# A change to a kernel

A Trainium2 kernel in raw Bass. Each change is traced through the code before it is run; then its result is given, and at the end why.

## The inputs

From the reference program:

~~~python
D_MODEL = 1024
BATCH = 1
SEQ = 256
DEPTH = 2
NSA_HEADS = 8
NSA_KV_GROUPS = 2
NSA_HPG = NSA_HEADS // NSA_KV_GROUPS
NSA_HEAD_DIM = 64
NSA_WIDTH = NSA_HEADS * NSA_HEAD_DIM
NSA_KV_WIDTH = NSA_KV_GROUPS * NSA_HEAD_DIM
NSA_N_KV = 6
CMP_BLOCK = 32
CMP_STRIDE = 16
SEL_BLOCK = 64
SEL_TOP_N = 16
WINDOW = 512
NSA_QBLOCK = 64
POOL_WINDOWS = (2, 4, 8, 16)
POOL_GROUPS = len(POOL_WINDOWS)
POOL_WIDTH = D_MODEL - NSA_WIDTH
POOL_GROUP_DIM = POOL_WIDTH // POOL_GROUPS
A_IN = NSA_WIDTH + NSA_N_KV * NSA_KV_WIDTH + 3 * NSA_HEADS + POOL_WIDTH
GLA_HEADS = 4
GLA_KEY_WIDTH = D_MODEL // 2
GLA_VAL_WIDTH = D_MODEL
GLA_DK = GLA_KEY_WIDTH // GLA_HEADS
GLA_DV = GLA_VAL_WIDTH // GLA_HEADS
GLA_GATE_RANK = 16
GLA_TAU = 16.0
GLA_CHUNK = 64
C_IN = 2 * GLA_KEY_WIDTH + 2 * GLA_VAL_WIDTH + GLA_GATE_RANK
D_FF = 4 * D_MODEL
N_EVEN = (DEPTH + 1) // 2
N_ODD = DEPTH // 2
ALPHA = (2 * DEPTH) ** 0.25
BETA = (8 * DEPTH) ** -0.25
LN_EPS = 1e-5
MASK_VALUE = -1e30
DEPTH_2 = 1
def setup_inputs(seed=0):
    out = dict(first_inputs(seed))
    for name, value in second_inputs(seed + 1).items():
        if name != "x":
            out[name + "_2"] = value
    return out
def setup_inputs(seed=0):
    import zlib
    import numpy as np
    out = dict(_drawn_inputs(seed))
    spreads = {}
    factors = {'a_cmp_pos': 8.0,
     'a_cmp_b1': 21.903,
     'c_gate_b': 5.487,
     'dn_norm_g_2': 2.846,
     'sgu_ln_g_2': 6.026,
     'sgu_ln_b_2': 37.303,
     'spatial_b_2': 2.9,
     'router_group_b_2': 6.204,
     'router_expert_b_2': 32.968,
     'ln2_b_2': 2.858}
    for name, (base, spread) in spreads.items():
        noise = np.random.default_rng([zlib.crc32(name.encode()), seed]).standard_normal(out[name].shape)
        drawn = base * np.exp(spread * noise) if base else spread * noise
        out[name] = __import__('jax').numpy.asarray(drawn.astype(out[name].dtype))
    for name, factor in factors.items():
        out[name] = (out[name] * factor).astype(out[name].dtype)
    return out
~~~

## The kernel

This version passes the check below. Parts that the changes do not touch are left out, as marked.

~~~python
from contextlib import ExitStack
import concourse.bass as bass
from concourse import mybir
ALU = mybir.AluOpType
ACT = mybir.ActivationFunctionType
AX = mybir.AxisListType
F32 = mybir.dt.float32
BF16 = mybir.dt.bfloat16
F32R = mybir.dt.float32r
P = 128
T = 256
TT = T // P
D = 1024
KT = D // P
BANK = 512
# ... lines 16 to 24 left out
NORM_EPS = 1e-6
NEG = -1e30
NCMP = (T - 32) // 16 + 1
# ... lines 28 to 33 stand in the diff
        return ap.broadcast_to(shape)
    with ExitStack() as ctx:
        def sb(name, shape, dt=F32):
            return ctx.enter_context(nc.sbuf_tensor(name, shape, dt))
        sems = {}
        def S(name):
            if name not in sems:
                sems[name] = ctx.enter_context(nc.semaphore(name))
            return sems[name]
        PS = ctx.enter_context(nc.psum_tensor("PS", [P, 8, BANK], F32))
# ... lines 44 to 46 left out
        xt = sb("xt", [P, TT, D])
        x_hi = sb("x_hi", [P, KT, T], F32R)
        x_lo = sb("x_lo", [P, KT, T], F32R)
        o_hi = sb("o_hi", [P, KT, T], F32R)
        o_lo = sb("o_lo", [P, KT, T], F32R)
        res = sb("res", [P, TT, D])
        gb = sb("gb", [P, 2, D])
        ident = sb("ident", [P, P])
        identb = sb("identb", [P, P], BF16)
        maskb = sb("maskb", [P, P], BF16)
        ones = sb("ones", [P, P])
        tri = sb("tri", [P, P])
        tril = sb("tril", [P, P])
        blk = sb("blk", [P, P])
        lvl = sb("lvl", [P, LEVELS, P], BF16)
        lvl0 = sb("lvl0", [P, P])
        cmk = sb("cmk", [P, TT, 16])
        cma = sb("cma", [P, TT, 16])
        hmask = sb("hmask", [P, 4])
        vec = sb("vec", [P, P])
        cw = sb("cw", [P, P])
# ... lines 68 to 75 left out
        st = sb("st", [P, 96])
        AR = sb("AR", [P, 15500])
        cst = sb("cst", [P, 4])
        def carve(off, *dims, p=P):
            n = 1
            for d in dims:
                n *= d
            v = AR[0:p, off:off + n]
            if len(dims) == 1:
                return v
            names = "abcd"[:len(dims)]
            kw = {names[i]: dims[i] for i in range(len(dims) - 1)}
            return v.rearrange(f"p ({' '.join(names)}) -> p {' '.join(names)}", **kw)
# ... lines 89 to 113 left out
        a_rc = carve(9056, 4, T)
# ... lines 115 to 127 left out
        c_la, c_t1 = carve(5120, TT, 512), carve(6144, TT, 512)
# ... lines 129 to 131 left out
        c_rs = carve(8192, 4, T)
# ... lines 133 to 136 left out
        s_q, s_k, s_v = carve(0, 4, T), carve(1024, 4, T), carve(2048, 4, T)
        s_o = s_q
        s_z = res[:].rearrange("p t (k n) -> p (t k) n", n=T)
        DB = 3072
        s_D, s_DT, s_qd, s_B, s_Ti, s_R, s_Y, s_Kb, s_Kd, s_Vb, s_Bl = (carve(DB + i * 1024, TT, 4, P) for i in range(11))
        s_A, s_QK, s_U, s_WT = s_D, s_DT, s_Y, s_Bl
        s_S = carve(DB + 11 * 1024, 2, 4, P)
# ... lines 144 to 150 stand in the diff
        u_u, u_v = carve(4096, TT, D), carve(6144, TT, D)
        u_wT, u_w = carve(8192, 8, P), carve(9216, 8, P)
        s_vn = sb("s_vn", [P, 4, P])
# ... lines 154 to 156 left out
        e_cb = carve(0, NEXP, T)
        e_cT = carve(4096, T, p=NEXP)
# ... lines 159 to 164 left out
        def cols(pre, src, c0, n, first=0):
# ... lines 166 to 168 left out
        def rowsof(pre, src, r0, n, first=0):
# ... lines 170 to 183 left out
        def mlp_stream(l):
            w1, w2 = A["mlp_w1"][l], A["mlp_w2"][l]
# ... lines 186 to 200 left out
        for hb in range(2):
# ... lines 202 to 234 left out
        use, used = {}, [0] * 8
        cmp_used = []
        reached = [0]
        pieces_for = {}
        def claim(pe, name, bank):
            n = used[bank]
            used[bank] += 1
            use[name] = bank, n
            if n:
                pe.wait_ge(S(f"evac{bank}"), n)
            return PS[:, bank, :]
        def close(ins, name, chunk=None):
            bank, n = use[name]
            ins.then_inc(S(f"full{bank}"), 1)
            pieces_for[name] = reached[0]
            if chunk is not None:
                release[chunk] = f"full{bank}", n + 1
# ... lines 252 to 255 left out
        def evacuated(ins, name):
            ins.then_inc(S(f"evac{use[name][0]}"), 1)
        def read_out(eng, name):
            bank, n = use[name]
            eng.wait_ge(S(f"evac{bank}"), n + 1)
        turn = [0]
        def nxt(lo=0, hi=8):
            turn[0] += 1
            return lo + turn[0] % (hi - lo)
        block = ctx.enter_context(nc.Block())
        @block.tensor
        def _(pe):
            passed = [0]
            mm = nc.tensor.matmul
            def spent(ins, chunk):
                passed[0] += 1
                ins.then_inc(S("w_spent"), 1)
                release[chunk] = "w_spent", passed[0]
            def take(chunk):
                m = part[chunk]
                reached[0] = m + 1
                pe.wait_ge(S("pieces_split"), m + 1)
                return m % PARTS
            def products(out, a_hi, a_lo, b_hi, b_lo, first, last):
# ... lines 280 to 293 stand in the diff
                wh, wl = colview(w_hi, n), colview(w_lo, n)
                ps = claim(pe, chunk, nxt(lo, hi))
                for t in range(TT):
                    for k in range(KT):
                        c = slice(t * P, (t + 1) * P)
                        ins = products(ps[:, t * W:(t + 1) * W], x_hi[:, k, c], x_lo[:, k, c], wh[:, k, :], wl[:, k, :], k == 0, k == KT - 1)
                close(ins, chunk, chunk)
            def by_rows(chunk, k0, pre, first, last):
                n = take(chunk)
                wh, wl = rowview(w_hi, n), rowview(w_lo, n)
                for t in range(TT):
                    for half in range(2):
                        if first:
                            claim(pe, (pre, t, half), 2 * t + half)
                        for k in range(2):
                            c, b = slice(t * P, (t + 1) * P), slice(half * BANK, (half + 1) * BANK)
# ... lines 310 to 313 left out
                if not last:
                    spent(ins, chunk)
            def with_x(ps, w, t=None):
                for i, x in enumerate((x_hi, x_lo)):
                    for k in range(KT):
                        if t is None:
                            ins = mm(ps, w[:, k, :], x[:, k, :].bitcast(F32), start=i + k == 0, stop=i * k == KT - 1)
                        else:
                            ins = mm(ps, x[:, k, t * P:(t + 1) * P].bitcast(F32), w[:, k, :], start=i + k == 0, stop=i * k == KT - 1)
                return ins
            def transposes(src, pre, lo=0, hi=8):
                for j in range(4):
                    ps = claim(pe, (pre, j), nxt(lo, hi))
                    for k in (2 * j, 2 * j + 1):
                        for t in range(TT):
                            o = (k - 2 * j) * T + t * P
# ... lines 330 to 350 stand in the diff
                wh, wl = colview(w_hi, n), colview(w_lo, n)
                ps = claim(pe, ("ak", i), nxt())
                for k in range(KT):
                    ins = products(ps[:, 0:T], wh[:, k, 0:P], wl[:, k, 0:P], x_hi[:, k, :], x_lo[:, k, :], k == 0, k == KT - 1)
                close(ins, ("ak", i))
                ps = claim(pe, ("av", i), nxt())
                for t in range(TT):
                    for k in range(KT):
                        c = slice(t * P, (t + 1) * P)
                        ins = products(ps[:, t * P:(t + 1) * P], x_hi[:, k, c], x_lo[:, k, c], wh[:, k, P:W], wl[:, k, P:W], k == 0, k == KT - 1)
# ... lines 361 to 458 left out
            pe.wait_ge(S("o_split"), TT + 2)
            for i in range(2, 4):
# ... lines 461 to 481 stand in the diff
                ps = claim(pe, ("gz", t), nxt())
                ins = mm(ps, c_a[:, t * P:(t + 1) * P], gw2, start=True, stop=True)
                close(ins, ("gz", t))
            for i in range(2):
                by_feature(("gk", i))
            for t in range(TT):
                read_out(pe, ("gz", t))
                ps = claim(pe, ("gb", t), nxt())
                for h in range(4):
                    ins = mm(ps[:, h * P:(h + 1) * P], c_la[:, t, h * P:(h + 1) * P], tri[:], start=True, stop=True)
# ... lines 492 to 494 left out
            for i in range(4):
                by_feature(("gr", i))
# ... lines 497 to 533 left out
            for j in range(2):
                read_out(pe, ("go", 2 * j + 1))
                ps = claim(pe, ("gn", j), nxt())
# ... lines 537 to 539 left out
                close(ins, ("gn", j))
            for i in range(4):
                pe.wait_ge(S("o_split"), TT + 2 + i + 1)
# ... lines 543 to 553 stand in the diff
                mm(ps[:, t * 8:t * 8 + 8], tri[:], s_sc[:, 1, t, :], start=True, stop=True)
            for t in range(TT):
# ... lines 556 to 562 stand in the diff
                    pe.wait_ge(S("qk_squares"), 4 * hb + j + 1)
                    ps = claim(pe, ("qn", hb, j), nxt())
                    ins = mm(ps, ones[:], s_sq[:, j % 2].rearrange("p a b -> p (a b)"), start=True, stop=True)
                    close(ins, ("qn", hb, j))
                if hb == 0:
                    by_feature(("z", 0))
# ... lines 569 to 573 left out
                pe.wait_ge(S("qk_normed"), 4 * hb + 4)
                pe.wait_ge(S("qkv_done"), 6 * hb + 6)
                for t in range(TT):
                    for what, rhs in (("kk", s_k), ("kq", s_q)):
# ... lines 578 to 657 left out
                for j in range(2):
                    pe.wait_ge(S("dn_squares"), 2 * hb + j + 1)
# ... lines 660 to 679 left out
            for t in range(TT):
                pe.wait_ge(S("sgu_v"), t + 1)
                for j in range(2):
                    ps = claim(pe, ("sp", t, j), nxt())
                    for g in range(4):
                        ins = mm(ps[:, g * P:(g + 1) * P], u_wT[:, 4 * j + g, :], u_v[:, t, (4 * j + g) * P:(4 * j + g + 1) * P], start=True, stop=True)
                    close(ins, ("sp", t, j))
            for t in range(TT):
                for j in range(2):
                    read_out(pe, ("sp", t, j))
            transposes(u_u, "gT")
            pe.wait_ge(S("o_split"), TT + 2 + 4 + 4 + 4)
            for i in range(4):
                by_feature(("yg", i), o_hi, o_lo)
            for i in range(4):
# ... lines 695 to 705 stand in the diff
                ins = nc.tensor.transpose(ps[0:NEXP, t * P:(t + 1) * P], e_sm[:, 15, t, :], ident[:])
            close(ins, "ct")
            read_out(pe, "ct")
            for j in range(NEXP // 2):
                ps = claim(pe, ("cb", j), nxt(4, 8))
                for e in (2 * j, 2 * j + 1):
# ... lines 712 to 719 stand in the diff
                    by_rows(("ed", e - 1), 2 * ((e - 1) % 4), "m5", e == 1, e == NEXP)
        @block.vector
        def _(ve):
            v = nc.vector
            steps = [0]
            def after(ins):
                steps[0] += 1
                ins.then_inc(S("vec_step"), 1)
                ve.wait_ge(S("vec_step"), steps[0])
            pieces = [0]
            def split_ahead(n):
                while pieces[0] < min(n + PARTS - 1, len(split)):
                    m = pieces[0]
                    pieces[0] += 1
                    ve.wait_ge(S("hi_split"), m + 1)
                    v.tensor_tensor(w_lo[:, m % PARTS], ring[:, index[split[m]] % RING], w_hi[:, m % PARTS].bitcast(F32), ALU.subtract)\
                        .then_inc(S("pieces_split"), 1)
            def bank(name):
                split_ahead(pieces_for[name])
                return full(ve, name)
            def read(name):
                split_ahead(pieces_for[name])
# ... lines 742 to 748 stand in the diff
            def layer_norm(l, alpha):
                for t in range(TT):
                    if l:
                        ve.wait_ge(S("xt_ready"), TT * (l - 1) + t + 1)
                    for n in range(2):
                        ps = bank((f"m{l}", t, n))
                        r = res[:, t, n * BANK:(n + 1) * BANK]
                        evacuated(v.scalar_tensor_tensor(r, xt[:, t, n * BANK:(n + 1) * BANK], alpha, ps, ALU.mult, ALU.add), (f"m{l}", t, n))
                        read((f"m{l}", t, n))
                        ins = v.bn_stats(st[:, 16 * t + 6 * n:16 * t + 6 * n + 6], r)
# ... lines 759 to 772 stand in the diff
                        for k in (2 * j, 2 * j + 1):
                            o = slice((k - 2 * j) * T, (k - 2 * j + 1) * T)
                            ins = v.tensor_scalar(n_v[:, j, o], ps[:, o], col(f"g{l}", k), col(f"b{l}", k), ALU.mult, ALU.add)
                        evacuated(ins, (f"nT{l}", j))
                        read((f"nT{l}", j))
                        after(v.tensor_copy(hi, n_v[:, j]))
                    else:
                        ve.wait_ge(S("x_hi"), 2 * l + j // 2 + 1)
                    v.tensor_tensor(lo, n_v[:, j], hi.bitcast(F32), ALU.subtract).then_inc(S("x_split"), 1)
            v.memset(rows, 0.0).then_inc(S("rows_zero"), 1)
            v.memset(ones[:], 1.0)
            v.memset(cst[:, 0:1], LN_EPS)
            v.memset(cst[:, 1:2], NORM_EPS)
# ... lines 786 to 802 stand in the diff
                    ins = v.tensor_copy(a_k2[64 * par:64 * par + 64, :, g, :], ps[64 * g:64 * g + 64, :, :, par])
            evacuated(ins, ("acmp", 0))
            read(("acmp", 0))
            read("vec")
            for kv in range(2):
                for h in range(2):
                    ins = v.tensor_tensor(a_kb[:, kv, 8 * h:8 * h + 8], a_k2[:, kv, :, 8 * h:8 * h + 120].rearrange("q g (c p) -> q p g c", p=8),
                                          posc[:, kv, 8 * h:8 * h + 8].unsqueeze(2).unsqueeze(3).broadcast_to([P, 8, 2, NCMP]), ALU.add)
# ... lines 811 to 813 left out
            ve.wait_ge(S("consts"), 1)
            evacuated(v.tensor_tensor(a_vc.rearrange("p i g d -> p i (g d)"), ps[:, P:2 * P].unsqueeze(1).broadcast_to([P, 4, P]),
                                      hmask[:].unsqueeze(2).broadcast_to([P, 4, P]), ALU.mult), "ac2")
# ... lines 817 to 827 left out
            ve.wait_ge(S("c_exp"), 1)
# ... lines 829 to 860 left out
            for t in range(TT):
                ve.wait_ge(S("attn_hi"), t + 1)
# ... lines 863 to 866 left out
            v.memset(cst[:, 2:3], 0.0).then_inc(S("o_split"), TT)
# ... lines 868 to 871 left out
            def feed_forward(l, ln):
                features(ln)
                for c in range(NFF):
# ... lines 875 to 877 left out
                    hi, lo = flat(o_hi[:, k:k + 2]), flat(o_lo[:, k:k + 2])
                    after(v.tensor_copy(hi, h))
                    v.tensor_tensor(lo, h, hi.bitcast(F32), ALU.subtract).then_inc(S("hidden"), 1)
# ... lines 881 to 883 left out
            ve.wait_ge(S("x_split"), 12)
# ... lines 885 to 887 left out
            for t in range(TT):
                ps = bank(("gz", t))
                ve.wait_ge(S("softplus"), t + 1)
# ... lines 891 to 900 left out
            ve.wait_ge(S("gla_scaled"), 1)
# ... lines 902 to 921 left out
            for h in range(4):
                if h % 2 == 0:
                    ve.wait_ge(S("gla_rstd"), h // 2 + 1)
# ... lines 925 to 936 left out
            evacuated(v.tensor_copy(s_ab[:], ps[:, 0:32].rearrange("p (t c) -> p t c", t=TT)), "ab")
            read("ab")
            v.tensor_tensor(y_, s_ab[:, :, 0:8], adt[:, 1:2].broadcast_to([P, TT, 8]), ALU.add).then_inc(S("ab_ready"), 1)
            ve.wait_ge(S("ab_act"), 1)
            ve.wait_ge(S("ab_ready"), 1)
# ... lines 942 to 946 left out
            evacuated(v.tensor_copy(s_sc[:, 2:4].rearrange("p a t h -> p (a t h)"), ps[:, 0:32]), "gc")
            read("gc")
            v.tensor_tensor(f_kd, glast, gcum, ALU.subtract).then_inc(S("gate_diff"), 1)
            ve.wait_ge(S("gate_exp"), 1)
            v.tensor_tensor(f_kb, e_g, beta, ALU.mult)
            for hb in range(2):
                hs = slice(4 * hb, 4 * hb + 4)
                if hb:
                    ve.wait_ge(S("o_split"), TT + 2 + 4 + 2)
                v.memset(s_raw[:, :, :, 0:3], 0.0).then_inc(S("raw_pad"), 1)
                for n in range(6):
                    name = ("qkv"[n // 2], 2 * hb + n % 2)
                    read(name)
                    ve.wait_ge(S("raw_pad"), hb + 1)
                    if n >= 2:
                        ve.wait_ge(S("qkv_done"), 6 * hb + n - 1)
                    first = (n // 2) * 8 + 4 * hb + 2 * (n % 2)
                    for tap in range(3, -1, -1):
                        for m in range(2):
                            o, x = s_acc[:, n % 2, m], s_raw[:, n % 2, m, tap:tap + T]
                            wt = cw[:, tap * 24 + first + m:tap * 24 + first + m + 1]
# ... lines 968 to 972 left out
                            after(ins)
                    ins.then_inc(S("convolved"), 1)
# ... lines 975 to 981 stand in the diff
                    return ap[:, t, hs].unsqueeze(2).broadcast_to([P, 4, P])
                for t in range(TT):
                    v.tensor_tensor(s_M[:, 4 * t:4 * t + 4], tri[:].unsqueeze(1).broadcast_to([P, 4, P]), per_head(g_, t), ALU.mult)\
                        .then_inc(S("gate_rows"), 1)
                for t in range(TT):
                    ps = bank(("GB", hb, t))
                    for h in range(4):
                        o, gc = slice(h * P, (h + 1) * P), gcum[:, t, 4 * hb + h:4 * hb + h + 1]
                        v.tensor_scalar(s_DT[:, t, h], ps[:, o], gc, 0.0, ALU.subtract, ALU.min)
                        ins = v.tensor_scalar(s_D[:, t, h], ps[:, o], gc, 0.0, ALU.subtract, ALU.max)
                    ins.then_inc(S("decay_args"), 1)
                    ve.wait_ge(S("decay_rows"), hb * TT + t + 1)
                    after(v.tensor_copy(s_el[:, :, 2 * t:2 * t + 2], s_qd[:, t].rearrange("p h (c x) -> p h c x", x=CH)[:, :, :, CH - 1]))
                    ins = v.tensor_tensor(s_qd[:, t], s_qd[:, t], s_q[:, :, t * P:(t + 1) * P], ALU.mult)
                    ins.then_inc(S("q_decayed"), 1)
                for t in range(TT):
                    ps = bank(("kk", hb, t))
                    ve.wait_ge(S("decay_masked"), hb * TT + t + 1)
# ... lines 1000 to 1011 left out
                for t in range(TT):
# ... lines 1013 to 1019 left out
                    ve.wait_ge(S("inv_start"), hb * TT + t + 1)
# ... lines 1021 to 1052 left out
                for j in range(2):
                    ve.wait_ge(S("dn_rstd"), 2 * hb + j + 1)
                    o = flat(s_on[:, 2 * j:2 * j + 2])
                    after(v.scalar_tensor_tensor(o, flat(s_o[:, 2 * j:2 * j + 2]), col("dn_g"), s_rn[:, j * BANK:(j + 1) * BANK], ALU.mult, ALU.mult))
                    read(("z", 2 * hb + j))
                    after(v.tensor_tensor(o, o, flat(s_z[:, 4 * hb + 2 * j:4 * hb + 2 * j + 2]), ALU.mult))
                    split_operand(o, 4 * hb + 2 * j)
            for i in range(4):
                ps = bank(("yd", i))
                read(("gd", i))
                evacuated(v.tensor_tensor(flat(s_y[:, 2 * i:2 * i + 2]), ps, flat(s_sg[:, 2 * i:2 * i + 2]), ALU.mult), ("yd", i))
            for i in range(4, 8):
                read(("uv", i))
            for t in range(TT):
                for i in range(2):
                    ins = v.bn_stats(st[:, 16 * t + 6 * i:16 * t + 6 * i + 6], u_v[:, t, i * BANK:(i + 1) * BANK])
# ... lines 1069 to 1077 stand in the diff
                for j in range(2):
                    for i in range(2):
                        read(("uv", 2 * j + i))
# ... lines 1081 to 1084 left out
                    evacuated(ins, ("sp", t, j))
            for j in range(4):
                ve.wait_ge(S("gated_hi"), j + 1)
                ps = bank(("gT", j))
                evacuated(v.tensor_tensor(flat(o_lo[:, 2 * j:2 * j + 2]), ps, flat(o_hi[:, 2 * j:2 * j + 2]).bitcast(F32), ALU.subtract), ("gT", j))
            read(("gT", 3))
            v.memset(cst[:, 2:3], 0.0).then_inc(S("o_split"), 4)
# ... lines 1092 to 1104 left out
            evacuated(v.tensor_tensor(e_lg, ps, brt[:].unsqueeze(1).broadcast_to([P, TT, 20]), ALU.add), "rl")
# ... lines 1106 to 1127 left out
            ve.wait_ge(S("router_exp"), 2)
# ... lines 1129 to 1146 left out
            for e in range(NEXP):
# ... lines 1148 to 1150 left out
                evacuated(v.tensor_tensor(e_uc[:, e % 2], ps, e_cb[:, e:e + 1].broadcast_to([P, 2, T]), ALU.mult), ("eu", e))
# ... lines 1152 to 1155 left out
                hi, lo = flat(o_hi[:, k:k + 2]), flat(o_lo[:, k:k + 2])
                after(v.tensor_copy(hi, flat(e_h[:, e % 2])))
                v.tensor_tensor(lo, flat(e_h[:, e % 2]), hi.bitcast(F32), ALU.subtract).then_inc(S("expert_h"), 1)
            layer_norm(5, ALPHA2)
        @block.scalar
        def _(act):
            a = nc.scalar.activation
            steps = [0]
            def after(ins):
                steps[0] += 1
                ins.then_inc(S("act_step"), 1)
                act.wait_ge(S("act_step"), steps[0])
            pieces = [0]
            def split_ahead(n):
                while pieces[0] < min(n + PARTS - 1, len(split)):
                    m = pieces[0]
                    pieces[0] += 1
                    arrived(act, split[m])
                    if m >= PARTS:
                        sem, value = release[split[m - PARTS]]
                        act.wait_ge(S(sem), value)
                    a(w_hi[:, m % PARTS], ring[:, index[split[m]] % RING], ACT.Copy).then_inc(S("hi_split"), 1)
            def bank(name):
                split_ahead(pieces_for[name])
                return full(act, name)
            def read(name):
                split_ahead(pieces_for[name])
                read_out(act, name)
            def copy(name, out, in_=None, scale=1.0, func=ACT.Copy):
                ps = bank(name)
                evacuated(a(out, ps if in_ is None else in_(ps), func, scale=scale), name)
            def flat(ap):
                return ap.rearrange("p a b -> p (a b)")
# ... lines 1189 to 1199 stand in the diff
                    ps = bank((f"nT{l}", j))
                    for k in (2 * j, 2 * j + 1):
                        o = slice((k - 2 * j) * T, (k - 2 * j + 1) * T)
                        ins = a(n_v[:, j, o], ps[:, o], ACT.Identity, scale=col(f"g{l}", k), bias=col(f"b{l}", k))
                    evacuated(ins, (f"nT{l}", j))
                    read((f"nT{l}", j))
                    a(flat(x_hi[:, 2 * j:2 * j + 2]), n_v[:, j], ACT.Copy).then_inc(S("x_hi"), 1)
            act.wait_ge(S("rows_zero"), 1)
            def load(dst, src):
                loads[0] += 1
                act.dma_start(dst, src).then_inc(S("small"), 16)
            loads = [0]
            for i, (name, l) in enumerate(LN_VECS):
# ... lines 1213 to 1234 left out
            for j in range(4):
                ps = bank(("xT", j))
                a(flat(x_hi[:, 2 * j:2 * j + 2]), ps, ACT.Copy).then_inc(S("x0_hi"), 1)
# ... lines 1238 to 1257 left out
            a(a_sc[:, :, :, 0:NCMP], a_sc[:, :, :, 0:NCMP], ACT.Exp).then_inc(S("c_exp"), 1)
# ... lines 1259 to 1281 left out
            for j in range(2):
                ps = bank(("ap", j))
                for g in (2 * j, 2 * j + 1):
                    o = slice((g - 2 * j) * T, (g - 2 * j + 1) * T)
                    ins = a(a_ps[:, j, o], ps[:, o], ACT.Copy, scale=col("pool_scale", g))
                evacuated(ins, ("ap", j))
            deviations(("m0", 1, 1))
            def feed_forward(l, ln):
                features(ln)
                for c in range(NFF):
                    copy((f"f{l}w1", c), f_h[:, c % 4], func=ACT.Relu)
                deviations((f"m{ln + 1}", 1, 1))
            feed_forward(0, 0)
            features(1)
            for j in range(2):
                copy(("gq", j), flat(c_q[:, 2 * j:2 * j + 2]), scale=float(P) ** -0.5)
# ... lines 1298 to 1304 stand in the diff
            for t in range(TT):
                ps = bank(("gb", t))
                a(flat(c_eb[:, t]), ps, ACT.Exp, scale=1.0 / 16)
                evacuated(a(flat(c_en[:, t]), ps, ACT.Exp, scale=-1.0 / 16), ("gb", t))
# ... lines 1309 to 1314 left out
                copy(("gk2", t), flat(c_k2[:, t]))
            for h in range(4):
                ps = bank(("go", h))
# ... lines 1318 to 1327 stand in the diff
            features(3)
            beta, g_, gcum, glast, f_kd, e_g, f_kb, y_ = (s_sc[:, i] for i in range(8))
            act.wait_ge(S("ab_ready"), 1)
            after(a(f_kb, y_, ACT.Abs))
            after(a(f_kb, f_kb, ACT.Exp, scale=-1.0))
            a(f_kb, f_kb, ACT.Ln, bias=1.0)
            a(adt[:, 0], adt[:, 0], ACT.Exp)
            a(beta, s_ab[:, :, 8:16], ACT.Exp, scale=-1.0).then_inc(S("ab_act"), 1)
            act.wait_ge(S("gate_diff"), 1)
            a(e_g, gcum, ACT.Exp)
            a(f_kd, f_kd, ACT.Exp).then_inc(S("gate_exp"), 1)
            def silu(hb, n):
# ... lines 1340 to 1359 stand in the diff
                act.wait_ge(S("raw_pad"), hb + 1)
                for n in range(6):
                    if n >= 2:
                        silu(hb, n - 2)
                    copy(("qkv"[n // 2], 2 * hb + n % 2), s_raw[:, n % 2, :, 3:3 + T], lambda ps: ps.rearrange("p (a b) -> p a b", a=2))
# ... lines 1365 to 1372 stand in the diff
                for t in range(TT):
                    ps = bank(("GB", hb, t))
                    act.wait_ge(S("decay_args"), hb * TT + t + 1)
                    evacuated(a(flat(s_qd[:, t]), ps, ACT.Exp), ("GB", hb, t))
                    a(flat(s_DT[:, t]), flat(s_DT[:, t]), ACT.Exp).then_inc(S("decay_rows"), 1)
                    a(flat(s_D[:, t]), flat(s_D[:, t]), ACT.Exp, scale=-1.0).then_inc(S("decay_exp"), 1)
# ... lines 1379 to 1387 left out
                    copy(("U", hb, t), flat(s_U[:, t]))
                    copy(("W", hb, t), flat(s_WT[:, t]))
# ... lines 1390 to 1397 stand in the diff
            for i in (4, 5, 6, 7, 0, 1, 2, 3):
                copy(("uv", i), (u_u if i < 4 else u_v)[:, :, (i % 4) * W:(i % 4 + 1) * W], lambda ps: ps.rearrange("p (t n) -> p t n", t=TT), func=ACT.Gelu)
# ... lines 1400 to 1406 left out
            for j in range(4):
                ps = bank(("gT", j))
# ... lines 1409 to 1414 stand in the diff
            for j in range(NEXP // 2):
                copy(("cb", j), flat(e_cb[:, 2 * j:2 * j + 2]))
            for e in range(NEXP):
                if e >= 2:
                    act.wait_ge(S("expert_h"), e - 1)
                copy(("eg", e), flat(e_sg[:, e % 2]), func=ACT.Silu)
            deviations(("m5", 1, 1))
        @block.gpsimd
        def _(pool):
            gp = nc.gpsimd
            steps = [0]
            def after(ins):
                steps[0] += 1
                ins.then_inc(S("pool_step"), 1)
                pool.wait_ge(S("pool_step"), steps[0])
# ... lines 1430 to 1432 left out
            def load_affine(n):
                for i in range(2):
                    gp.dma_start(gb[:, i, :], AFF[n][i].unsqueeze(0).broadcast_to([P, D])).then_inc(S("affine"), 16)
            def keep(ap, pattern, base, mult, fill=0.0):
                after(gp.affine_select(out=ap, in_=ap, compare_op=ALU.is_ge, fill=fill, base=base, pattern=pattern, channel_multiplier=mult))
# ... lines 1438 to 1451 stand in the diff
                keep(grid(ap, CH), [[CH, P // CH], [0, CH]], CH - 1, -1)
            keep(tri[:], [[1, P]], 0, -1)
            keep(tril[:], [[-1, P]], -1, 1)
            for l in range(LEVELS):
                b = 1 << l
                ap = grid(lvl[:, l], 2 * b)
                keep(ap, [[-2 * b, P // 2 // b], [0, 2 * b]], 0, 1)
                keep(ap, [[2 * b, P // 2 // b], [0, 2 * b]], b - 1, -1)
                keep(ap, [[0, P // 2 // b], [1, 2 * b]], -b, 0)
            keep(grid(lvl0[:], 2), [[-2, P // 2], [0, 2]], -1, 1)
            keep(grid(lvl0[:], 2), [[2, P // 2], [0, 2]], 1, -1)
            keep(grid(lvl0[:], 2), [[0, P // 2], [-1, 2]], 0, 0)
            keep(cmk[:], [[P, TT], [-16, 16]], -31, 1)
            keep(hmask[:], [[-32, 4]], 0, 1)
            keep(hmask[:], [[32, 4]], 31, -1)
            gp.tensor_scalar(cma[:], cmk[:], -1.0, -NEG, ALU.add, ALU.mult).then_inc(S("consts"), 1)
# ... lines 1468 to 1470 left out
            ins.then_inc(S("win_counts"), 1)
            pool.wait_ge(S("win_recip"), 1)
# ... lines 1473 to 1484 left out
            gp.tensor_tensor(a_r, a_r, ua[:, :, 16:E], ALU.subtract).then_inc(S("pooled"), 1)
            def affine(n, l):
                for t in range(TT):
                    pool.wait_ge(S("affine"), 32 * (n + 1))
                    pool.wait_ge(S("normed"), l * TT + t + 1)
                    after(gp.tensor_tensor(xt[:, t, :], res[:, t, :], gb[:, 0, :], ALU.mult))
                    gp.tensor_tensor(xt[:, t, :], xt[:, t, :], gb[:, 1, :], ALU.add).then_inc(S("xt_ready"), 1)
# ... lines 1492 to 1496 left out
            pool.wait_ge(S("x_split"), 12)
            gp.dma_start(gw2[0:16, :], A["c_gate_w2"][0]).then_inc(S("gate_w"), 16)
            gp.dma_start(gw2[16:17, :], A["c_gate_b"]).then_inc(S("gate_w"), 16)
# ... lines 1500 to 1503 left out
            for hb in range(2):
                for t in range(TT):
                    pool.wait_ge(S("decay_exp"), hb * TT + t + 1)
                    gp.tensor_tensor(s_DT[:, t], s_DT[:, t], bmask(tri[:]), ALU.mult)
                    gp.tensor_tensor(s_D[:, t], s_D[:, t], bmask(tril[:]), ALU.mult).then_inc(S("decay_masked"), 1)
                for l in range(1, LEVELS):
                    for t in range(TT):
# ... lines 1511 to 1513 left out
                        gp.tensor_tensor(s_Bl[:, t], s_B[:, t], bmask(lvl[:, l]), ALU.mult).then_inc(S("level_mask"), 1)
            pool.wait_ge(S("o_split"), TT + 2 + 4 + 4)
            gp.dma_start(u_w, A["spatial_w_2"][0].rearrange("g t s -> t g s")).then_inc(S("sp_w"), 16)
# ... lines 1517 to 1519 left out
            for t in range(TT):
# ... lines 1521 to 1523 left out
                gp.tensor_tensor(u_v[:, t, :], u_v[:, t, :], gb[:, 1, :], ALU.add).then_inc(S("sgu_v"), 1)
# ... lines 1525 to 1529 left out
        def _(sp):
            sp.dma_start(xt[:], A["x"][0].rearrange("(t p) d -> p t d", p=P)).then_inc(S("x_in"), 16)
            for n, (name, parts) in enumerate(chunks):
# ... lines 1533 to 1538 left out
                for (p0, pn), src, (k, c) in parts:
# ... lines 1540 to 1544 left out
                    sp.dma_start(dst, src).then_inc(S(f"weights{n % RING}"), 16)
            for t in range(TT):
                sp.wait_ge(S("xt_ready"), 5 * TT + t + 1)
                sp.dma_start(out[0, t * P:(t + 1) * P, :], xt[:, t, :]).then_inc(S("stored"), 16)
# ... lines 1549 to 1568 left out
~~~

## The check

Each version is built for the chip and then run in the instruction-level simulator with its race detector on. The run must end, and the outputs must be finite and agree with the reference within bounds. A version can fail by a data race, a semaphore race, a deadlock, NaN or inf, wrong values, a read of memory that it has not written, or a refusal by the build. The simulator fills memory that was never written with NaN and refuses most reads of bytes that still belong to an earlier tile.

## Change 1, to the kernel above

~~~diff
--- before.py
+++ after.py
@@ -28,6 +28,7 @@
 NFF = 16
 NEXP = 16
 SMALL = 16 * 30
+SPLIT_ORDER = (1, 0, 3, 2)
 LEVELS = 6
 def build(nc, A, out):
     def bc(ap, shape):
@@ -144,7 +145,7 @@
         s_raw = carve(DB, 2, 2, 3 + T)
         s_acc = carve(DB + 1040, 2, 2, T)
         s_sq = carve(DB + 2064, 2, 2, T)
-        s_rn = carve(DB + 3088, 2 * BANK)
+        s_rn = carve(DB + 3088, 4 * BANK)
         s_M = carve(DB + 6 * 1024, 8, P)
         s_on = carve(DB, 4, T)
         s_sg, s_y = carve(0, 8, T), carve(2048, 8, T)
@@ -280,14 +281,19 @@
                 mm(out, a_hi, b_hi, start=first, stop=False, skip_group_check=True)
                 mm(out, a_hi, b_lo, start=False, stop=False, skip_group_check=True)
                 return mm(out, a_lo, b_hi, start=False, stop=last, skip_group_check=True)
-            def by_feature(chunk, a_hi=x_hi, a_lo=x_lo, lo=0, hi=8):
+            def by_feature(chunk, a_hi=x_hi, a_lo=x_lo, lo=0, hi=8, ready=None, layer=None):
                 n = take(chunk)
                 wh, wl = colview(w_hi, n), colview(w_lo, n)
                 ps = claim(pe, chunk, nxt(lo, hi))
+                order = list(range(KT)) if layer is None else [2 * j + i for j in SPLIT_ORDER for i in range(2)]
                 for m in range(2):
-                    for k in range(KT):
+                    for i, k in enumerate(order):
+                        if m == 0 and i % 2 == 0 and ready is not None:
+                            read_out(pe, ready[k // 2])
+                        if m == 0 and i % 2 == 0 and layer is not None:
+                            pe.wait_ge(S("x_split"), 4 * (layer + 1) + i // 2 + 1)
                         c = slice(m * P, (m + 1) * P)
-                        ins = products(ps[:, m * T:(m + 1) * T], wh[:, k, c], wl[:, k, c], a_hi[:, k, :], a_lo[:, k, :], k == 0, k == KT - 1)
+                        ins = products(ps[:, m * T:(m + 1) * T], wh[:, k, c], wl[:, k, c], a_hi[:, k, :], a_lo[:, k, :], i == 0, i == KT - 1)
                 close(ins, chunk, chunk)
             def by_token(chunk, lo=0, hi=8):
                 n = take(chunk)
@@ -330,21 +336,31 @@
                             ins = nc.tensor.transpose(ps[:, o:o + P], src[:, t, k * P:(k + 1) * P], ident[:])
                     close(ins, (pre, j))
             def norm_transposes(l):
-                pe.wait_ge(S("normed"), TT * (l + 1))
-                transposes(res, f"nT{l}", 4, 8)
+                for j in range(4):
+                    claim(pe, (f"nT{l}", j), nxt(4, 8))
+                for t in range(TT):
+                    pe.wait_ge(S("normed"), TT * l + t + 1)
+                    for j in range(4):
+                        ps = PS[:, use[f"nT{l}", j][0], :]
+                        for i in range(2):
+                            k, o = 2 * j + i, i * T + t * P
+                            ins = nc.tensor.transpose(ps[:, o:o + P], res[:, t, k * P:(k + 1) * P], ident[:])
+                        if t == TT - 1:
+                            close(ins, (f"nT{l}", j))
             def x_ready(l):
                 pe.wait_ge(S("x_split"), 4 * (l + 2))
+            pe.wait_ge(S("identity"), 1)
+            pe.wait_ge(S("x_in"), 16)
+            transposes(xt, "xT")
+            by_feature(("aq", 0), ready=[("xT", j) for j in range(4)])
+            x_ready(-1)
+            by_feature(("aq", 1))
             pe.wait_ge(S("consts"), 1)
             pe.wait_ge(S("small"), SMALL)
-            ps = claim(pe, "vec", 0)
+            ps = claim(pe, "vec", nxt())
             nc.tensor.transpose(ps[:, 0:P], rows, ident[:])
             ins = nc.tensor.transpose(ps[:, P:2 * P], rowc, ident[:])
             close(ins, "vec")
-            pe.wait_ge(S("x_in"), 16)
-            transposes(xt, "xT")
-            x_ready(-1)
-            by_feature(("aq", 0))
-            by_feature(("aq", 1))
             by_feature(("acmp", 0))
             for i in range(2):
                 n = take(("akv", i))
@@ -461,21 +477,19 @@
                 by_rows(("aout", i), 2 * i, "m0", False, i == 3)
             def feed_forward(l, ln):
                 norm_transposes(ln)
-                x_ready(ln)
                 for c in range(NFF + 1):
                     if c < NFF:
-                        by_feature((f"f{l}w1", c), lo=4, hi=8)
+                        by_feature((f"f{l}w1", c), lo=4, hi=8, layer=ln if c == 0 else None)
                     if c:
                         pe.wait_ge(S("hidden"), l * NFF + c)
                         by_rows((f"f{l}w2", c - 1), 2 * ((c - 1) % 4), f"m{ln + 1}", c == 1, c == NFF)
             feed_forward(0, 0)
             norm_transposes(1)
-            x_ready(1)
+            by_feature(("gq", 0), layer=1)
             ps = claim(pe, "ga", nxt())
             ins = with_x(ps[0:16, 0:T], wsm)
             close(ins, "ga")
-            for i in range(2):
-                by_feature(("gq", i))
+            by_feature(("gq", 1))
             read_out(pe, "ga")
             pe.wait_ge(S("gate_w"), 32)
             for t in range(TT):
@@ -543,11 +557,12 @@
                 by_rows(("gout", i), 2 * i, "m2", i == 0, i == 3)
             feed_forward(1, 2)
             norm_transposes(3)
-            x_ready(3)
+            by_feature(("q", 0), layer=3)
             ps = claim(pe, "ab", nxt())
             for t in range(TT):
                 ins = with_x(ps[:, t * 16:t * 16 + 16], wsm2, t)
             close(ins, "ab")
+            by_feature(("q", 1))
             pe.wait_ge(S("dn_gates"), 1)
             ps = claim(pe, "gc", nxt())
             for t in range(TT):
@@ -556,7 +571,7 @@
                 ins = mm(ps[:, 16 + t * 8:24 + t * 8], blk[:], s_sc[:, 1, t, :], start=True, stop=True)
             close(ins, "gc")
             for hb in range(2):
-                for name in "qkv":
+                for name in "qkv" if hb else "kv":
                     for i in range(2):
                         by_feature((name, 2 * hb + i))
                 for j in range(4):
@@ -695,11 +710,13 @@
                 pe.wait_ge(S("o_split"), TT + 2 + 4 + 4 + 4 + i + 1)
                 by_rows(("sout", i), 2 * i, "m4", i == 0, i == 3)
             norm_transposes(4)
-            x_ready(4)
+            by_feature(("eg", 0), lo=0, hi=4, layer=4)
             ps = claim(pe, "rl", nxt(4, 8))
             for t in range(TT):
                 ins = with_x(ps[:, t * 32:t * 32 + 20], wrt, t)
             close(ins, "rl")
+            by_feature(("eu", 0), lo=0, hi=4)
+            by_feature(("eg", 1), lo=0, hi=4)
             pe.wait_ge(S("combined"), 1)
             ps = claim(pe, "ct", nxt(4, 8))
             for t in range(TT):
@@ -712,8 +729,9 @@
                     ins = mm(ps[:, (e - 2 * j) * T:(e - 2 * j + 1) * T], ident[0:NEXP, e:e + 1].broadcast_to([NEXP, P]), e_cT[:], start=True, stop=True)
                 close(ins, ("cb", j))
             for e in range(NEXP + 1):
-                if e < NEXP:
+                if 1 < e < NEXP:
                     by_feature(("eg", e), lo=4, hi=8)
+                if 0 < e < NEXP:
                     by_feature(("eu", e), lo=4, hi=8)
                 if e:
                     pe.wait_ge(S("expert_h"), e)
@@ -742,7 +760,7 @@
                 read_out(ve, name)
             def flat(ap):
                 return ap.rearrange("p a b -> p (a b)")
-            def split_operand(src, k, hi=True):
+            def split_operand(src, k):
                 h, lo = flat(o_hi[:, k:k + 2]), flat(o_lo[:, k:k + 2])
                 after(v.tensor_copy(h, src))
                 v.tensor_tensor(lo, src, h.bitcast(F32), ALU.subtract).then_inc(S("o_split"), 1)
@@ -759,14 +777,14 @@
                     after(ins)
                     v.bn_aggr(st[:, 16 * t + 12:16 * t + 14], st[:, 16 * t:16 * t + 12]).then_inc(S("variance"), 1)
                 for t in range(TT):
-                    ve.wait_ge(S("rstd"), n_norm[0] * TT + t + 1)
-                    ve.wait_ge(S("variance"), n_norm[0] * TT + t + 1)
-                    v.tensor_scalar(res[:, t, :], res[:, t, :], st[:, 16 * t + 12:16 * t + 13], st[:, 16 * t + 14:16 * t + 15],
+                    ve.wait_ge(S("deviation"), n_norm[0] * TT + t + 1)
+                    after(v.reciprocal(st[:, 16 * t + 15:16 * t + 16], st[:, 16 * t + 14:16 * t + 15]))
+                    v.tensor_scalar(res[:, t, :], res[:, t, :], st[:, 16 * t + 12:16 * t + 13], st[:, 16 * t + 15:16 * t + 16],
                                     ALU.subtract, ALU.mult).then_inc(S("normed"), 1)
                 n_norm[0] += 1
             n_norm = [0]
             def features(l):
-                for j in (1, 0, 3, 2):
+                for j in SPLIT_ORDER:
                     hi, lo = flat(x_hi[:, 2 * j:2 * j + 2]), flat(x_lo[:, 2 * j:2 * j + 2])
                     if j % 2:
                         ps = bank((f"nT{l}", j))
@@ -786,17 +804,17 @@
             v.memset(a_g1v, 0.0)
             v.memset(a_pc, 0.0)
             v.memset(a_u[0][:, :, 0:16], 0.0).then_inc(S("vec_consts"), 1)
-            ve.wait_ge(S("win_counts"), 1)
-            v.reciprocal(a_rc, a_rc).then_inc(S("win_recip"), 1)
-            ps = bank("vec")
-            v.tensor_copy(vec[:], ps[:, 0:P])
-            evacuated(v.tensor_copy(cw[:], ps[:, P:2 * P]), "vec")
             for j in range(4):
                 ve.wait_ge(S("x0_hi"), j + 1)
                 ps = bank(("xT", j))
                 evacuated(v.tensor_tensor(flat(x_lo[:, 2 * j:2 * j + 2]), ps, flat(x_hi[:, 2 * j:2 * j + 2]).bitcast(F32), ALU.subtract), ("xT", j))
                 read(("xT", j))
             v.memset(cst[:, 2:3], 0.0).then_inc(S("x_split"), 4)
+            ve.wait_ge(S("win_counts"), 1)
+            v.reciprocal(a_rc, a_rc).then_inc(S("win_recip"), 1)
+            ps = bank("vec")
+            v.tensor_copy(vec[:], ps[:, 0:P])
+            evacuated(v.tensor_copy(cw[:], ps[:, P:2 * P]), "vec")
             ps = bank(("acmp", 0)).rearrange("p (v n e) -> p v n e", v=2, e=2)
             for par in range(2):
                 for g in range(2):
@@ -975,7 +993,7 @@
                 for n in range(4):
                     ve.wait_ge(S("qk_rnorm"), 4 * hb + n + 1)
                     x = flat((s_q if n < 2 else s_k)[:, 2 * (n % 2):2 * (n % 2) + 2])
-                    v.scalar_tensor_tensor(x, x, float(P) ** -0.5 if n < 2 else 1.0, s_rn[:, (n % 2) * BANK:(n % 2) * BANK + BANK],
+                    v.scalar_tensor_tensor(x, x, float(P) ** -0.5 if n < 2 else 1.0, s_rn[:, n * BANK:(n + 1) * BANK],
                                            ALU.mult, ALU.mult).then_inc(S("qk_normed"), 1)
                 ve.wait_ge(S("qk_normed"), 4 * hb + 4)
                 def per_head(ap, t):
@@ -1069,9 +1087,9 @@
                 after(ins)
                 v.bn_aggr(st[:, 16 * t + 12:16 * t + 14], st[:, 16 * t:16 * t + 12]).then_inc(S("variance"), 1)
             for t in range(TT):
-                ve.wait_ge(S("rstd"), n_norm[0] * TT + t + 1)
-                ve.wait_ge(S("variance"), n_norm[0] * TT + t + 1)
-                v.tensor_scalar(u_v[:, t, :], u_v[:, t, :], st[:, 16 * t + 12:16 * t + 13], st[:, 16 * t + 14:16 * t + 15],
+                ve.wait_ge(S("deviation"), n_norm[0] * TT + t + 1)
+                after(v.reciprocal(st[:, 16 * t + 15:16 * t + 16], st[:, 16 * t + 14:16 * t + 15]))
+                v.tensor_scalar(u_v[:, t, :], u_v[:, t, :], st[:, 16 * t + 12:16 * t + 13], st[:, 16 * t + 15:16 * t + 16],
                                 ALU.subtract, ALU.mult).then_inc(S("sgu_normed"), 1)
             n_norm[0] += 1
             for t in range(TT):
@@ -1189,11 +1207,10 @@
             n_norm = [0]
             def deviations(name):
                 split_ahead(pieces_for[name])
+                a(cst[:, 3:4], cst[:, 0:1], ACT.Sqrt)
                 for t in range(TT):
                     act.wait_ge(S("variance"), n_norm[0] * TT + t + 1)
-                    r = st[:, 16 * t + 14:16 * t + 15]
-                    after(a(r, st[:, 16 * t + 13:16 * t + 14], ACT.Ln, bias=cst[:, 0:1]))
-                    a(r, r, ACT.Exp, scale=-0.5).then_inc(S("rstd"), 1)
+                    a(st[:, 16 * t + 14:16 * t + 15], st[:, 16 * t + 13:16 * t + 14], ACT.Sqrt, bias=cst[:, 0:1]).then_inc(S("deviation"), 1)
                 n_norm[0] += 1
             def features(l):
                 for j in (0, 2):
@@ -1298,7 +1315,10 @@
             for t in range(TT):
                 ps = bank(("gz", t))
                 after(a(c_t1[:, t, :], ps, ACT.Abs))
-                after(a(c_t1[:, t, :], c_t1[:, t, :], ACT.Exp, scale=-1.0))
+            for t in range(TT):
+                ins = a(c_t1[:, t, :], c_t1[:, t, :], ACT.Exp, scale=-1.0)
+            after(ins)
+            for t in range(TT):
                 a(c_t1[:, t, :], c_t1[:, t, :], ACT.Ln, bias=1.0).then_inc(S("softplus"), 1)
             for j in range(2):
                 copy(("gk", j), flat(c_k[:, 2 * j:2 * j + 2]))
@@ -1318,10 +1338,11 @@
                 a(flat(c_o[:, 2 * h:2 * h + 2]), ps, ACT.Copy)
                 evacuated(a(flat(c_sq[:, 2 * h:2 * h + 2]), ps, ACT.Square), ("go", h))
             for j in range(2):
+                ps = bank(("gn", j))
+                evacuated(a(flat(c_rs[:, 2 * j:2 * j + 2]), ps, ACT.Ln, scale=1.0 / T, bias=cst[:, 0:1]), ("gn", j))
+            for j in range(2):
+                read(("gn", j))
                 r = flat(c_rs[:, 2 * j:2 * j + 2])
-                ps = bank(("gn", j))
-                evacuated(a(r, ps, ACT.Ln, scale=1.0 / T, bias=cst[:, 0:1]), ("gn", j))
-                read(("gn", j))
                 a(r, r, ACT.Exp, scale=-0.5).then_inc(S("gla_rstd"), 1)
             deviations(("m2", 1, 1))
             feed_forward(1, 2)
@@ -1340,20 +1361,20 @@
                 act.wait_ge(S("convolved"), 6 * hb + n + 1)
                 dst = (s_q, s_k, s_v)[n // 2]
                 a(flat(dst[:, 2 * (n % 2):2 * (n % 2) + 2]), flat(s_acc[:, n % 2]), ACT.Silu).then_inc(S("qkv_done"), 1)
-            def rnorm(what, hb, n, N, src, scale, sums, out, taken):
-                if n < N:
-                    if n >= 2:
-                        bank((what, hb, n - 2))
-                    a(flat(s_sq[:, n % 2]), flat(src(n)), ACT.Square).then_inc(S(sums), 1)
-                if n:
-                    m = n - 1
-                    if m >= 2:
-                        act.wait_ge(S(taken), hb * N + m - 1)
-                    r = s_rn[:, (m % 2) * BANK:(m % 2) * BANK + BANK]
-                    ps = bank((what, hb, m))
-                    evacuated(a(r, ps, ACT.Ln, scale=scale, bias=cst[:, 1:2]), (what, hb, m))
+            def rnorm(what, hb, N, src, scale, sums, out):
+                def r(m):
+                    return s_rn[:, m * BANK:(m + 1) * BANK]
+                for n in range(N + 1):
+                    if n < N:
+                        if n >= 2:
+                            bank((what, hb, n - 2))
+                        a(flat(s_sq[:, n % 2]), flat(src(n)), ACT.Square).then_inc(S(sums), 1)
+                    if n:
+                        ps = bank((what, hb, n - 1))
+                        evacuated(a(r(n - 1), ps, ACT.Ln, scale=scale, bias=cst[:, 1:2]), (what, hb, n - 1))
+                for m in range(N):
                     read((what, hb, m))
-                    a(r, r, ACT.Exp, scale=-0.5).then_inc(S(out), 1)
+                    a(r(m), r(m), ACT.Exp, scale=-0.5).then_inc(S(out), 1)
             for hb in range(2):
                 if hb:
                     act.wait_ge(S("o_split"), TT + 2 + 4 + 2)
@@ -1365,8 +1386,7 @@
                 silu(hb, 4)
                 silu(hb, 5)
                 act.wait_ge(S("qkv_done"), 6 * hb + 6)
-                for n in range(5):
-                    rnorm("qn", hb, n, 4, lambda n: (s_q if n < 2 else s_k)[:, 2 * (n % 2):2 * (n % 2) + 2], 1.0, "qk_squares", "qk_rnorm", "qk_normed")
+                rnorm("qn", hb, 4, lambda n: (s_q if n < 2 else s_k)[:, 2 * (n % 2):2 * (n % 2) + 2], 1.0, "qk_squares", "qk_rnorm")
                 if hb == 0:
                     act.wait_ge(S("xt_ready"), 4 * TT)
                     copy(("z", 0), flat(s_z[:, 0:2]), func=ACT.Silu)
@@ -1390,8 +1410,7 @@
                 for n in range(NCH):
                     copy(("ot", hb, n), s_o[:, :, n * CH:(n + 1) * CH], lambda ps: ps[:, 0:T].rearrange("p (h t) -> p h t", h=4))
                 read(("ot", hb, NCH - 1))
-                for n in range(3):
-                    rnorm("dn", hb, n, 2, lambda n: s_o[:, 2 * n:2 * n + 2], 1.0 / P, "dn_squares", "dn_rstd", "none")
+                rnorm("dn", hb, 2, lambda n: s_o[:, 2 * n:2 * n + 2], 1.0 / P, "dn_squares", "dn_rstd")
             act.wait_ge(S("o_split"), TT + 2 + 4 + 4)
             for i in range(4):
                 copy(("gd", i), flat(s_sg[:, 2 * i:2 * i + 2]), func=ACT.Sigmoid)
@@ -1409,6 +1428,7 @@
                 a(flat(o_hi[:, 2 * j:2 * j + 2]), ps, ACT.Copy).then_inc(S("gated_hi"), 1)
             deviations(("m4", 1, 1))
             features(4)
+            split_ahead(pieces_for["rl"])
             for i, k in enumerate((3, 7)):
                 act.wait_ge(S("router_arg"), i + 1)
                 a(e_sm[:, k, :, 0:4], e_sm[:, k, :, 0:4], ACT.Exp).then_inc(S("router_exp"), 1)
@@ -1438,14 +1458,15 @@
             load_affine(0)
             def grid(ap, b):
                 return ap.rearrange("p (k b) -> p k b", b=b)
-            for ap in (ident[:], tri[:], tril[:], blk[:], lvl0[:], cmk[:], hmask[:], lvl[:]):
+            after(gp.memset(ident[:], 1.0))
+            keep(ident[:], [[-1, P]], 0, 1)
+            keep(ident[:], [[1, P]], 0, -1)
+            gp.tensor_copy(identb[:], ident[:]).then_inc(S("identity"), 1)
+            for ap in (tri[:], tril[:], blk[:], lvl0[:], cmk[:], hmask[:], lvl[:]):
                 ins = gp.memset(ap, 1.0)
             gp.memset(caus, 0.0)
             after(gp.iota(a_ci.bitcast(mybir.dt.int32), pattern=[[1, T]], base=1, channel_multiplier=0))
-            keep(ident[:], [[-1, P]], 0, 1)
-            keep(ident[:], [[1, P]], 0, -1)
             keep(caus, [[-1, P]], 0, 1, NEG)
-            gp.tensor_copy(identb[:], ident[:])
             gp.tensor_copy(maskb[:], caus)
             for ap in (tri[:], tril[:], blk[:]):
                 keep(grid(ap, CH), [[-CH, P // CH], [0, CH]], 0, 1)
~~~

### Trace

1. The diff, in order.
- `SPLIT_ORDER`; `s_rn` grows from 2 to 4 banks' worth at `AR` 6160.
- `by_feature` gains `ready` and `layer`, with per-pair waits on evac or `x_split`.
- `norm_transposes` claims four banks first, then loops t outside.
- PE prologue: xT, aq0 and aq1 precede "vec", whose bank comes from `nxt()`.
- PE: w1 c=0, gq0, q0 and eg0 take `layer=`. ga, ab, gc and rl move behind one or two chunks. eu0 and eg1 are hoisted to banks 0-3.
- DVE: reciprocal of a deviation into `st` column 15; prologue order; `s_rn` indexed by n.
- ACT: Sqrt with a dummy into `cst[:,3]`; softplus, gn and rnorm regrouped; `split_ahead(pieces_for["rl"])` added.
- Pool: `ident` built first, with semaphore `identity`.

2. `s_rn` space. 3072+3088 = 6160, and 6160+2048 = 8208. `s_sq` ends at 6160 and `s_M` starts at 9216. The growth covers `s_Ti` (7168 to 8192) and 16 columns of `s_R`. At hb=1 ACT first passes `o_split` TT+2+4+2, behind the hb=0 work. No overlap with a live buffer is visible.

3. rnorm without the `taken` wait. For qn, m = 0..3 each have their own slice, and DVE reads slice n after `qk_rnorm` 4hb+n+1. All Ln come before all Exp, and `read` waits for evac before each Exp. Nothing is overwritten early.

4. `by_feature` with `layer`. The order is k = 2,3,0,1,6,7,4,5. For layer 0 the waits are `x_split` 5, 6, 7, 8, and DVE increments in order j = 1,0,3,2. Each pair is ready when read, and the last wait equals the former `x_ready(0)` = 8. The start and stop flags follow i, so the first executed product starts the group. For aq0, evac of xT j is attached to the subtract that writes `x_lo`, which is what the products need.

5. `norm_transposes`. Four `nxt(4, 8)` calls give four distinct banks. t=0 waits `normed` TT*l+1, and t=1 closes each bank. A later transpose clears written-bits but not the t=0 data, as the Trainium skill's PSUM page states for `first_mm`. Readers wait for full. Closed.

6. Statistics. ACT writes column 14 after `variance`; DVE waits `deviation`, which lies behind its own bn_aggr, then `after(reciprocal)` into column 15 (columns 15 and 31 of 96). Other users of `cst[:,3]` are not printed. ScalarE is strict FIFO, so in softplus the awaited Exp of t=1 also covers t=0.

7. Does moving small PSUM results behind a chunk disturb the weight pieces? `close` stores `pieces_for[name] = reached[0]`, and `take` sets `reached[0] = m + 1`. On DVE and ACT, `bank` and `read` first run `split_ahead(n)`, which brings the total to n+PARTS-1. DVE does `ve.wait_ge(S("hi_split"), m + 1)` per piece, and only ACT's own `split_ahead` increments `hi_split`. So DVE may ask for n only if ACT reaches n without depending on what DVE does afterwards.

8. Case ga: n rises by one (past gq0). After `features(1)`, ACT runs `copy(("gq", 0))`, which has the same n and needs nothing from DVE's ga work. Closed by that copy.

9. Case rl. Let E be the piece index of eg0. The n of rl is E+1. ACT would otherwise go from `features(4)` to `act.wait_ge(S("router_arg"), i + 1)`, but the new `split_ahead(pieces_for["rl"])` stands before it. It releases up to piece E+PARTS-1, needing the release of piece E-1, which is spent. Closed. The order eg0, eu0, eg1, eu1, ed0 is unchanged. ed0 claims banks 0-3, and ACT evacuates eg0 and eg1 without `expert_h`, DVE eu0.

10. Case ab. Let Q be the piece index of q0. PE order is nT3 (closed with reached Q), then `by_feature(("q", 0), layer=3)` (reached becomes Q+1), then ab closed. So `pieces_for["ab"]` = Q+1; before the change it was Q.
- ACT after feed_forward(1, 2): `features(3)` uses only nT3 names, n = Q, total Q+PARTS-1 pieces, so `hi_split` stands at Q+PARTS-1. The following lines are the `beta, ...` views and `act.wait_ge(S("ab_ready"), 1)`. No split is between them.
- DVE: `read("ab")` runs `split_ahead(Q+1)`, total Q+PARTS, if `bank("ab")` in the unprinted lines has not done so already. The last piece has m = Q+PARTS-1 and waits `hi_split` >= Q+PARTS.
- `ab_ready` is incremented only by the tensor_tensor after `read("ab")`.

11. Can anything break that cycle? The `min(..., len(split))` cap does not bite: many chunks (k, v, z, the gates, experts) follow q0. ACT's counter cannot be further on, since every ACT call so far uses a name closed before q0 was taken. PARTS cancels out: ACT lacks exactly one piece for any value. PE cannot help, since it does not increment `hi_split`; it itself ends at `dn_gates`, which depends on the gate work. This assumes the chunk list, not printed, puts q0 next after the last f1w2, as the piece ring's consumption order requires. So ACT waits for `ab_ready` from DVE, while DVE waits for `hi_split` from ACT.

12. Case gc: n = Q+2, and ACT waits `gate_diff` with no split either. The same pattern, met later.

13. Prologue "vec": n = 2 now. ACT must reach PARTS+1 pieces, which the aq1 copy would do; lines 1238 to 1257 are left out, so nothing is claimed. Pool: `identity` follows the `ident` selects, each waited for by `after`, before PE's transposes.

14. Weighing. The space, ordering and PSUM checks close. The ab cycle is independent of timing and comes before any output is stored. The rl site received an explicit split, and the ab site has none. The forecast is a hang at the fourth norm's gates, with ACT on `ab_ready` and DVE on `hi_split`.

Verdict before the run: it deadlocks (chance of passing: 5 in 100).

### Result

The version deadlocked.

~~~text
DeadlockException: Deadlock detected!
simulate(): machine quiescent with 24 timeline(s) still parked — deadlock:
  core 0 I-10154: parked on SemWait { wait: SyncWait { sync_type: semaphore, id: 150, ant_name: Some("hi_split"), wait_mode: sem_ge_imm, wait_value: Some(94), wait_reg: None }, receive_overhead_ns: 7 }
  core 0 I-11920: parked on SemWait { wait: SyncWait { sync_type: semaphore, id: 164, ant_name: Some("ab_ready"), wait_mode: sem_ge_imm, wait_value: Some(1), wait_reg: None }, receive_overhead_ns: 8 }
[cut]
~~~

## Trying a fix

Step 10 found it: DVE is parked on `hi_split` >= 94, the step's Q+PARTS, and ACT on `ab_ready` >= 1; the rest is cut. ACT must split up to `pieces_for["ab"]` before that wait, and, for step 12's twin, up to `pieces_for["gc"]` before `gate_diff`.

~~~diff
--- before.py
+++ after.py
@@ -1349,4 +1349,5 @@
             features(3)
             beta, g_, gcum, glast, f_kd, e_g, f_kb, y_ = (s_sc[:, i] for i in range(8))
+            split_ahead(pieces_for["ab"])
             act.wait_ge(S("ab_ready"), 1)
             after(a(f_kb, y_, ACT.Abs))
@@ -1355,4 +1356,5 @@
             a(adt[:, 0], adt[:, 0], ACT.Exp)
             a(beta, s_ab[:, :, 8:16], ACT.Exp, scale=-1.0).then_inc(S("ab_act"), 1)
+            split_ahead(pieces_for["gc"])
             act.wait_ge(S("gate_diff"), 1)
             a(e_g, gcum, ACT.Exp)
~~~

For "ab" the last extra piece needs the release of piece Q-1, and for "gc" that of Q, the chunk q0; PE finishes both without the gate results, so neither call adds a cycle. The order of q0, q1, k0 stays. Still unrun are the larger `s_rn`, the regrouped `rnorm` and the hoisted experts. Their printed counts close, and `copy(("cb", j))` supplies the pieces for "ct", but left-out lines could hide a race there. Chance of passing: 85 in 100.

The patched version passed the check.

The run confirms that ACT hangs at neither wait and that the rest of change 1 passes; the patched version was not run on a chip. It cures the fault, since ACT now makes the pieces before it blocks. The added calls demand nothing beyond what the waits already demanded: DVE needs the same pieces before it can signal. That 94 is Q+PARTS rests on the left-out chunk list, and the "gc" hunk was not tested alone.

## Why change 1 failed

The rule comes from the code: DVE may ask for n+PARTS-1 pieces under a name only if ACT, the one engine that raises `hi_split`, reaches that count before it waits on anything that DVE signals after that split. Before the change "ab" and "gc" closed with n = Q, which `features(3)` had covered.

A chip would hang too (not run): both are real semaphore waits, and the Trainium skill's hang page lists unsatisfiable waits as a cause.

The trace in hindsight. The forecast was right. Steps 7, 10 and 11 decided it and hold. Step 2 is slightly off: the old `s_rn` already reached 7184, so the growth covers `s_Ti` only from there; its conclusion does not change.

Step 11 assumed that the unprinted chunk list puts q0 next after the last f1w2, and step 10 left the unprinted `bank("ab")` lines open. The two parked semaphores fit whichever of `bank` and `read` asks first. Step 13 claimed nothing from left-out lines, and the patched version keeps that prologue and passes.

The second hang, step 12 on "gc", does not arise in the patched version, which adds a split there. That this wait alone would hang was not run, though the arithmetic gives it. Step 9's closure for rl stands in the patched version.

To carry over. When a weight-consuming block is moved ahead of another PSUM result, recompute that result's recorded piece count. Then check that the engine producing the split pieces reaches the count before it waits on anything the reader signals after its own split.
